# A change to a kernel

A Trainium2 kernel in Tile for eight cores. Each change is traced through the code before it is run; then its result is given, and at the end why.

## The inputs

From the reference program:

~~~python
D_MODEL = 2048
BATCH = 1
SEQ = 512
DEPTH = 1
D_A = D_MODEL // 2
HEAD_SIZE = 64
N_HEADS_A = D_A // HEAD_SIZE
LORA_W = 64
LORA_A = 64
D_B = D_MODEL // 2
CONV_GROUPS = 16
CONV_WIDTH = 3
N_BRANCH = 2
RMS_EPS = 1e-6
GN_EPS = 64e-5
COLS_A = 3 * D_A + LORA_W + LORA_A
OFF_ZA = COLS_A
OFF_B = OFF_ZA + D_A
OFF_GATE = OFF_B + 4 * D_B
N_IN = OFF_GATE + N_BRANCH * D_MODEL
kernel_name = "hybrid_rwkv7_shortconv_gated_merge"
_drawn_inputs = setup_float32
def setup_float32(seed: int = 0) -> dict:
    key = jax.random.key(0)
    ks = jax.random.split(key, 24)
    L, D = DEPTH, D_MODEL
    nrm = lambda k, s, sc: jax.random.normal(k, s, jnp.float32) * sc
    return {
        "x": nrm(ks[0], (BATCH, SEQ, D), 1.0),
        "c": nrm(ks[1], (BATCH, D), 1.0),
        "ada_w": nrm(ks[2], (L, D, 3 * D), 0.5 * D ** -0.5),
        "ada_b": nrm(ks[3], (L, 3 * D), 0.01),
        "pre_gain": 1.0 + nrm(ks[4], (L, D), 0.05),
        "post_gain": 1.0 + nrm(ks[5], (L, D), 0.05),
        "w_in": nrm(ks[6], (L, D, N_IN), D ** -0.5),
        "mu_shift": jax.random.uniform(ks[7], (L, COLS_A), jnp.float32),
        "w0": nrm(ks[8], (L, D_A), 1.0),
        "w2": nrm(ks[9], (L, LORA_W, D_A), 0.5 * LORA_W ** -0.5),
        "a0": nrm(ks[10], (L, D_A), 0.5),
        "a2": nrm(ks[11], (L, LORA_A, D_A), 0.5 * LORA_A ** -0.5),
        "k_k": 0.85 + nrm(ks[12], (L, D_A), 0.05),
        "k_a": 1.0 + nrm(ks[13], (L, D_A), 0.05),
        "r_k": nrm(ks[14], (L, N_HEADS_A, HEAD_SIZE), 0.1),
        "lnx_gain": 1.0 + nrm(ks[15], (L, D_A), 0.05),
        "lnx_bias": nrm(ks[16], (L, D_A), 0.01),
        "conv_w": nrm(ks[17], (L, CONV_WIDTH, D_B), CONV_WIDTH ** -0.5),
        "p_a": nrm(ks[18], (L, D_A, D), D_A ** -0.5),
        "p_b": nrm(ks[19], (L, D_B, D), D_B ** -0.5),
        "w_out": nrm(ks[20], (L, D, D), D ** -0.5),
    }
def setup_float32(seed=0):
    import zlib
    import numpy as np
    out = dict(_drawn_inputs(seed))
    spreads = {}
    factors = {'ada_b': 4.421,
     'post_gain': 3.69,
     'w2': 3.985,
     'k_k': 36.959,
     'k_a': 4.656,
     'lnx_gain': 6.495,
     'lnx_bias': 51.062}
    for name, (base, spread) in spreads.items():
        noise = np.random.default_rng([zlib.crc32(name.encode()), seed]).standard_normal(out[name].shape)
        drawn = base * np.exp(spread * noise) if base else spread * noise
        out[name] = __import__('jax').numpy.asarray(drawn.astype(out[name].dtype))
    for name, factor in factors.items():
        out[name] = (out[name] * factor).astype(out[name].dtype)
    return out
def setup_inputs():
    return {k: jnp.asarray(v).astype(jnp.bfloat16) for k, v in setup_float32(0).items()}
~~~

## The kernel

This version passes the check below. Lines that stand in the diff are not repeated here, as marked.

~~~python
import concourse.bass as bass
from concourse import mybir
BF = mybir.dt.bfloat16
F32 = mybir.dt.float32
ALU = mybir.AluOpType
ACT = mybir.ActivationFunctionType
AX = mybir.AxisListType
KAP = 0.6065306597126334
ALL = ("core_a", "core_b", "hbm")
G = [list(range(8))]
def input_shard_spec():
    s1 = (None, ALL)
    return {
        "x": (None, None, ALL),
        "pre_gain": s1, "post_gain": s1,
        "w0": s1, "a0": s1, "k_k": s1, "k_a": s1,
        "lnx_gain": s1, "lnx_bias": s1,
        "r_k": (None, ALL, None),
        "w2": (None, None, ALL), "a2": (None, None, ALL),
        "conv_w": (None, None, ALL),
        "p_a": (None, None, ALL), "p_b": (None, None, ALL), "w_out": (None, None, ALL),
    }
def kernel(tc, ins, outs):
    nc = tc.nc
# ... lines 25 to 33 stand in the diff
         tc.sbuf_pool(name="cj", bufs=4) as cj, \
         tc.psum_pool(name="pj", bufs=3) as pj, \
         tc.psum_pool(name="sc", bufs=4) as sc, \
         tc.psum_pool(name="sm", bufs=1) as sm, \
         tc.sbuf_pool(name="mr", bufs=2) as mr:
        def t_(shape, dt, name):
            return sb.tile(shape, dt, name=name)
        def f_(name):
            return rf.tile([128, 512], F32, name=name, tag="rf")
        def b_(name):
            return rb.tile([128, 512], BF, name=name, tag="rb")
        TAGS = {"P1": "ta", "P8": "ta", "N4t": "ta", "X3": "ta", "T1": "tb", "T4": "tb", "X1": "tb",
                "T2": "tc", "TD": "tc", "X2": "tc", "P2": "td", "NN": "td", "P4": "te", "N2": "te"}
        def c_(shape, dt, name):
            return cj.tile(shape, dt, name=name, tag=TAGS.get(name[:-1], name[:-1]))
        def pjt():
            return pj.tile([128, 512], F32, name="pjt")
        def sct(shape):
            return sc.tile(shape, F32, name="sct")
        def smt(shape):
            return sm.tile(shape, F32, name="smt")
        SY = nc.sync
        wv = ins["w_in"].rearrange("l (ko p) n -> p (l ko) n", p=128)
        av = ins["ada_w"].rearrange("l (ko p) n -> p (l ko) n", p=128)
        mu, ab = ins["mu_shift"], ins["ada_b"]
        crow = t_([16, 128], BF, "crow")
        arow = t_([10, 128], BF, "arow")
        prow = t_([14, 128], BF, "prow")
        xs = t_([128, 4, 256], BF, "xs")
# ... lines 63 to 77 stand in the diff
        def gated(d):
            if gate[0] is not None:
                tc.add_manual_dep(d.ins, gate[0].ins.name, mybir.DependencyInfo(mybir.DependencyClass.Sync, mybir.DependencyReason.DATA), reason="after gather")
        def ld(o, i):
            gated(SY.dma_start(out=o, in_=i))
        def wload(name, off, n, dst=None, dyn=True):
            W[name] = t_([128, 16, n], BF, "w_" + name) if dst is None else dst
            for kh in range(2):
                ks = slice(kh * 8, kh * 8 + 8)
                ld(W[name][:, ks, :], wv[:, ks, bass.ds(pid * n + off, n)] if dyn else wv[:, ks, off:off + n])
        mhalf = t_([128, 8], F32, "mhalf")
# ... lines 89 to 94 stand in the diff
            P.affine_select(out=o, in_=i, pattern=pat, compare_op=op, fill=0.0, base=base, channel_multiplier=cm)
        ident = t_([128, 128], BF, "ident")
        sel(ident[:], ones[:], [[-1, 128]], ALU.is_equal, 0, 1)
        for i, n in enumerate(["w0", "a0", "k_k", "k_a"]):
            P.dma_start(out=prow[i:i + 1, :], in_=ins[n][:, :])
        P.dma_start(out=prow[4:5, :], in_=ins["r_k"].rearrange("l h n -> l (h n)"))
        one5 = t_([128, 512], BF, "one5")
        V.memset(one5[:], 1.0)
        par = t_([128, 64], F32, "par")
        pr = lambda i: par[:, i:i + 1]
        pp = smt([128, 16])
        T.matmul(pp[:], lhsT=crow[:], rhs=ident[0:16, 0:16], start=True, stop=True)
        cth = t_([128, 16], F32, "cth")
        S.activation(cth[:], pp[:], ACT.Tanh, scale=0.5)
        chalf = t_([128, 16], F32, "chalf")
# ... lines 110 to 124 stand in the diff
            rs = t_([128, n], F32, "ssr" + tag)
            rpow(rs[:], tot[:])
# ... lines 127 to 140 stand in the diff
        pp1 = smt([128, 10])
        T.matmul(pp1[:], lhsT=arow[:], rhs=ident[0:10, 0:10], start=True, stop=True)
        apar = t_([128, 10], F32, "apar")
        V.tensor_copy(apar[:], pp1[:])
        xps = []
        for i in range(2):
            ps = pjt()
            for j in range(4):
                T.matmul(ps[:, j * 128:(j + 1) * 128], lhsT=xs[:, j, i * 128:(i + 1) * 128], rhs=dg[:, j], start=True, stop=True)
            xps.append(ps)
        mod = smt([128, 4])
        first = True
        for q, k0, k1 in ((1, 0, 8), (0, 0, 8), (1, 8, 16), (0, 8, 14), (0, 14, 16)):
                for i in range(2):
                    for k in range(k0, k1):
                        c = 2 * q + i
                        T.matmul(mod[:, c:c + 1], lhsT=ada[:, q, k, i * 128:(i + 1) * 128], rhs=cact[:, k:k + 1],
                                 start=first, stop=(k == 15), skip_group_check=True)
                        first = False
        modb = t_([128, 4], F32, "modb")
# ... lines 161 to 199 stand in the diff
        P.tensor_mul(mLd[:], mL[:], b16f)
        mLo = t_([128, 128], BF, "mLo")
        P.tensor_sub(mLo[:], mL[:], mLd[:])
        b2 = t_([128, 2], BF, "b2")
        P.tensor_copy(b2[:], b64[:, :, 0])
        pp2 = smt([128, 14])
        T.matmul(pp2[:], lhsT=prow[:], rhs=ident[0:14, 0:14], start=True, stop=True)
        par = t_([128, 14], F32, "par")
        V.tensor_copy(par[:], pp2[:])
        pr = lambda i: par[:, i:i + 1]
        dv = t_([128, 12], F32, "dv")
        V.tensor_scalar(out=dv[:, 0:4], in0=par[:, 7:11], scalar1=-1.0, scalar2=1.0, op0=ALU.mult, op1=ALU.add)
        V.tensor_scalar(out=dv[:, 4:6], in0=par[:, 0:2], scalar1=0.5, scalar2=None, op0=ALU.mult)
        V.tensor_scalar(out=dv[:, 6:7], in0=pr(3), scalar1=0.5, scalar2=None, op0=ALU.mult)
        V.tensor_scalar(out=dv[:, 7:8], in0=pr(3), scalar1=-0.5, scalar2=1.0, op0=ALU.mult, op1=ALU.add)
        V.tensor_scalar(out=dv[:, 8:11], in0=par[:, 4:7], scalar1=0.25, scalar2=None, op0=ALU.mult)
        rkm = t_([128, 128], BF, "rkm")
        V.tensor_scalar(out=rkm[:], in0=b64f, scalar1=dv[:, 8:9], scalar2=None, op0=ALU.mult)
        def proj(name, c0=0, t0=0, n=512):
            ps = pj.tile([128, n], F32, name="pjt")
            q = 0
            for i in range(2):
                for r in range(8):
# ... lines 223 to 246 stand in the diff
        wload("cg", OB + 1024, 128)
        wload("hb", OB + 2048, 128)
        wload("zb", OB + 3072, 128)
        wload("bg", OB, 128)
        wload("za", 3200, 128)
        adg = sb.tile([128, 16, 256], BF, name="adg", tag="w2")
        ld(adg[:], av[:, :, bass.ds(pid * 256 + 4096, 256)])
        wload("gb", 8320 + 2048, 256)
        wload("ga", 8320, 256)
        pb_w = t_([128, 8, 256], BF, "pb_w")
        ld(pb_w[:], ins["p_b"].rearrange("l (k p) n -> p (l k) n", p=128))
        pa_w = t_([128, 8, 256], BF, "pa_w")
# ... lines 259 to 293 stand in the diff
        P.memset(E[:, 0:1], 0.0)
        V.tensor_tensor_scan(out=E[:, 1:513], data0=thw[:], data1=one5[:], initial=0.0, op0=ALU.add, op1=ALU.add)
        mid = E[:, 64:513:128]
        midb = mid.unsqueeze(2).to_broadcast([128, 4, 128])
        Fm = f_("Fm")
        V.tensor_tensor(out=r4(Fm[:]), in0=r4(E[:, 1:513]), in1=midb, op=ALU.subtract)
        Fp = f_("Fp")
        P.tensor_tensor(out=r4(Fp[:]), in0=r4(E[:, 0:512]), in1=midb, op=ALU.subtract)
        xneg = f_("xneg")
        S.activation(xneg[:], Fm[:], ACT.Exp, scale=KAP / 2)
        xprv = f_("xprv")
        S.activation(xprv[:], Fp[:], ACT.Exp, scale=-KAP / 2)
        xpos = f_("xpos")
        S.activation(xpos[:], Fm[:], ACT.Exp, scale=-KAP / 2)
# ... lines 308 to 313 stand in the diff
        kk = f_("kk")
        V.tensor_mul(kk[:], kr[:], rn[:])
        AR = t_([128, 4, 2, 128], BF, "AR")
        V.scalar_tensor_tensor(out=AR[:, :, 0, :], in0=r4(kk[:]), scalar=-0.5, in1=r4(xprv[:]), op0=ALU.mult, op1=ALU.mult)
        bb = f_("bb")
        V.scalar_tensor_tensor(out=bb[:], in0=tha[:], scalar=1.0, in1=kk[:], op0=ALU.add, op1=ALU.mult)
        Bc = b_("Bc")
        V.tensor_mul(Bc[:], bb[:], xneg[:])
        fac = f_("fac")
        S.activation(fac[:], tha[:], ACT.Identity, scale=dv[:, 6:7], bias=dv[:, 7:8])
        k2 = f_("k2")
# ... lines 325 to 349 stand in the diff
            n = lambda s: s + str(j)
            js = slice(j * 128, (j + 1) * 128)
            X0 = c_([128, 2, 128], BF, n("X0"))
            tk = t_([128, 3, 128], BF, n("tk"))
            pt = sct([128, 4, 128])
            T.matmul(pt[:, 0], lhsT=AR[:, j, 0, :], rhs=ident[:], start=True, stop=True)
            T.matmul(pt[:, 1], lhsT=Bc[:, js], rhs=ident[:], start=True, stop=True)
            T.matmul(pt[:, 2], lhsT=Kc[:, js], rhs=ident[:], start=True, stop=True)
            T.matmul(pt[:, 3], lhsT=vb[:, js], rhs=ident[:], start=True, stop=True)
            S.copy(tk[:], pt[:, 1:4])
            S.copy(X0[:, :, 0:64], pt[:, 0].rearrange("p (h c) -> p h c", h=2))
            yield
            MB = t_([128, 2, 256], BF, n("MB"))
            MK = t_([128, 2, 256], BF, n("MK"))
            ARj = AR[:, j].rearrange("p a t -> p (a t)")
# ... lines 365 to 377 stand in the diff
            V.tensor_tensor(out=Mo[:], in0=p3[:], in1=mLo[:].unsqueeze(1).to_broadcast([128, 2, 128]), op=ALU.mult)
            P1t = MB[:, :, 0:128]
            yield
            p4 = sct([128, 2, 64])
            for h in range(2):
                T.matmul(p4[:, h], lhsT=MK[:, h, 0:128], rhs=tk[:, 2, 64 * h:64 * h + 64], start=True, stop=True)
            S.copy(X0[:, :, 64:128], p4[:])
            yield
            T1 = c_([128, 2, 128], BF, n("T1"))
            V.tensor_tensor(out=T1[:], in0=P1t, in1=ident2, op=ALU.add)
            def square(Pn, Pt, nm, eng):
                ps = sct([128, 2, 2, 128])
                for h in range(2):
                    T.matmul(ps[:, 0, h], lhsT=Pt[:, h], rhs=Pn[:, h], start=True, stop=True)
                    T.matmul(ps[:, 1, h], lhsT=Pn[:, h], rhs=Pt[:, h], start=True, stop=True)
                o = c_([128, 2, 2, 128], BF, n(nm))
                (S.copy if eng == 0 else V.tensor_copy)(o[:], ps[:])
                return o[:, 0], o[:, 1]
            def one(L, R, nm, eng, addT=None):
                ps = sct([128, 2, R.shape[-1]])
                for h in range(2):
                    T.matmul(ps[:, h], lhsT=L[:, h], rhs=R[:, h], start=True, stop=True)
                o = c_([128, 2, R.shape[-1]], BF, n(nm))
                if addT is not None:
                    V.tensor_tensor(out=o[:], in0=ps[:], in1=addT, op=ALU.add)
                else:
                    (S.copy if eng == 0 else V.tensor_copy)(o[:], ps[:])
                return o[:]
            P2, P2t = square(P1[:], P1t, "P2", 0)
            yield
            P4, P4t = square(P2, P2t, "P4", 0)
            yield
            T2 = one(P2, T1[:], "T2", 1, T1[:])
            yield
            P8 = one(P4t, P4, "P8", 0)
            yield
            T4 = one(P4, T2, "T4", 1, T2)
            yield
            TD = one(P8, T4, "TD", 1, T4)
            yield
            ps = sct([128, 2, 2, 128])
            for h in range(2):
                T.matmul(ps[:, 0, h], lhsT=TD[:, h], rhs=Mo[:, h], start=True, stop=True)
                T.matmul(ps[:, 1, h], lhsT=Mo[:, h], rhs=TD[:, h], start=True, stop=True)
            NN = c_([128, 2, 2, 128], BF, n("NN"))
            S.copy(NN[:], ps[:])
            N1, N1t = NN[:, 0], NN[:, 1]
            yield
            N2, N2t = square(N1, N1t, "N2", 0)
            yield
            N4t = one(N2, N2t, "N4t", 0)
            yield
            X1 = one(TD, X0[:], "X1", 1)
            yield
            X2 = one(N4t, X1, "X2", 1, X1)
            yield
            X3 = one(N2t, X2, "X3", 1, X2)
            yield
            ps = sct([128, 2, 128])
            for h in range(2):
                T.matmul(ps[:, h], lhsT=N1t[:, h], rhs=X3[:, h], start=True, stop=True)
            Xf = t_([128, 2, 2, 64], BF, n("Xf"))
            V.tensor_tensor(out=Xf[:].rearrange("p a h c -> p h a c"), in0=ps[:].rearrange("p h (a c) -> p h a c", a=2), in1=X3.rearrange("p h (a c) -> p h a c", a=2), op=ALU.add)
            yield
            pg = sct([128, 128])
            T.matmul(pg[:], lhsT=Xf[:, 0].rearrange("p h c -> p (h c)"), rhs=tk[:, 0], start=True, stop=True)
            Gt = t_([128, 128], BF, n("Gt"))
            V.tensor_tensor(out=Gt[:], in0=pg[:], in1=b64f, op=ALU.mult)
            yield
            pq = sct([128, 128])
            for h in range(2):
                T.matmul(pq[64 * h:64 * h + 64], lhsT=Xf[:, 0, h], rhs=MB[:, h, 128:256], start=True, stop=True)
            Qt = t_([128, 128], BF, n("Qt"))
            V.tensor_tensor(out=Qt[:], in0=pq[:], in1=AR[:, j, 1, :], op=ALU.add)
            Xq[j] = (Xf, Gt, Qt, MB, MK, tk)
        gens = [scan_tile(j) for j in range(4)]
        live = list(gens)
        while live:
            for g in list(live):
                try:
                    next(g)
                except StopIteration:
                    live.remove(g)
        yt = []
        Sm = None
        for j in range(4):
            Xf, Gt, Qt, MB, MK, tk = Xq[j]
            py = sct([128, 128])
            for h in range(2):
                hs = slice(64 * h, 64 * h + 64)
                T.matmul(py[:, hs], lhsT=MK[:, h, 128:256], rhs=tk[:, 2, hs], start=(h == 0), stop=False, skip_group_check=True)
                T.matmul(py[:, hs], lhsT=MB[:, h, 128:256], rhs=Xf[:, 1, h], start=False, stop=(j == 0 and h == 1), skip_group_check=True)
            if j > 0:
                T.matmul(py[:], lhsT=Qt[:], rhs=Sm[:], start=False, stop=True, skip_group_check=True)
            st6 = c_([128, 2, 6], F32, "st%d" % j)
            mv = t_([128, 2, 2], F32, "mv%d" % j)
            for h in range(2):
                V.bn_stats(out=st6[:, h], in_=py[:, 64 * h:64 * h + 64])
                V.bn_aggr(out=mv[:, h], in_=st6[:, h])
            V.tensor_scalar(out=mv[:, :, 1], in0=mv[:, :, 1], scalar1=64e-5, scalar2=None, op0=ALU.add)
            rv = t_([128, 2], F32, "rv%d" % j)
            rpow(rv[:], mv[:, :, 1])
            yn = t_([128, 128], BF, "yn%d" % j)
            nm = t_([128, 2], F32, "nm%d" % j)
            V.scalar_tensor_tensor(out=nm[:], in0=mv[:, :, 0], scalar=-1.0, in1=rv[:], op0=ALU.mult, op1=ALU.mult)
            for h in range(2):
                hs = slice(64 * h, 64 * h + 64)
                S.activation(yn[:, hs], py[:, hs], ACT.Identity, scale=rv[:, h:h + 1], bias=nm[:, h:h + 1])
            yt.append(yn)
            if j < 3:
                pS = sct([128, 128])
                T.matmul(pS[:], lhsT=tk[:, 0], rhs=Xf[:, 1].rearrange("p h c -> p (h c)"), start=True, stop=False)
                T.matmul(pS[:], lhsT=tk[:, 1], rhs=tk[:, 2], start=False, stop=(j == 0))
                if j > 0:
                    T.matmul(pS[:], lhsT=ident[:], rhs=Sm[:], start=False, stop=False)
                    T.matmul(pS[:], lhsT=Gt[:], rhs=Sm[:], start=False, stop=True)
                Sm = t_([128, 128], BF, "Sm%d" % j)
                V.scalar_tensor_tensor(out=Sm[:], in0=pS[:], scalar=dl[:, j:j + 1], in1=b64f, op0=ALU.mult, op1=ALU.mult)
        PIECES = [(0, 256), (256, 128), (384, 128)]
        u = t_([128, 514], F32, "u")
        P.memset(u[:, 0:2], 0.0)
        ygt = sb.tile([128, 8, 1024], BF, name="ygt", tag="big1")
        mgt = sb.tile([128, 8, 1024], BF, name="mgt", tag="big3")
        mmt = sb.tile([128, 1024], BF, name="mmt", tag="hmm")
        os_ = t_([128, 4, 256], F32, "os")
        sso = t_([128, 4], F32, "sso")
        def silu2(name, t0, n):
            ps = proj(name, 0, t0, n)
            th = f_("th_" + name)
            S.activation(th[:, 0:n], ps[:], ACT.Tanh, scale=0.5)
            o = b_("si_" + name)
            V.scalar_tensor_tensor(out=o[:, 0:n], in0=th[:, 0:n], scalar=1.0, in1=ps[:], op0=ALU.add, op1=ALU.mult)
            return o
        gp = t_([128, 256], F32, "gp")
        def gate_row():
            pgt = smt([128, 2])
            for i in range(2):
                for k in range(16):
                    T.matmul(pgt[:, i:i + 1], lhsT=adg[:, k, i * 128:(i + 1) * 128], rhs=cact[:, k:k + 1], start=(i + k == 0), stop=(k == 15), skip_group_check=True)
            gch = t_([128, 2], F32, "gch")
            V.tensor_add(gch[:], pgt[:], apar[:, 8:10])
            V.tensor_mul(gch[:], gch[:], apar[:, 2:4])
            gd = t_([128, 2, 128], BF, "gd")
            for i in range(2):
                V.tensor_scalar(out=gd[:, i], in0=ident[:], scalar1=gch[:, i:i + 1], scalar2=None, op0=ALU.mult)
            pgp = smt([128, 256])
            T.matmul(pgp[:], lhsT=ones[:], rhs=gd[:].rearrange("p i c -> p (i c)"), start=True, stop=True)
            S.copy(gp[:], pgp[:])
        def conv(t0, n):
            pcg = proj("cg", 0, t0, n)
            cg = f_("cg")
            S.copy(cg[:, 0:n], pcg[:])
            phb = proj("hb", 0, t0, n)
            V.tensor_mul(u[:, 2 + t0:2 + t0 + n], phb[:], cg[:, 0:n])
            c1 = f_("c1")
            S.activation(c1[:, 0:n], u[:, 2 + t0:2 + t0 + n], ACT.Identity, scale=pr(13))
            V.scalar_tensor_tensor(out=c1[:, 0:n], in0=u[:, 1 + t0:1 + t0 + n], scalar=pr(12), in1=c1[:, 0:n], op0=ALU.mult, op1=ALU.add)
            V.scalar_tensor_tensor(out=c1[:, 0:n], in0=u[:, t0:t0 + n], scalar=pr(11), in1=c1[:, 0:n], op0=ALU.mult, op1=ALU.add)
            zb = silu2("zb", t0, n)
            pbg = proj("bg", 0, t0, n)
            V.scalar_tensor_tensor(out=c1[:, 0:n], in0=c1[:, 0:n], scalar=0.25, in1=pbg[:], op0=ALU.mult, op1=ALU.mult)
            yms = []
            for p0, pn in PIECES:
                ym = t_([128, 2, pn], BF, "ym%d" % p0)
                V.tensor_mul(ym[:, 1], c1[:, p0:p0 + pn], zb[:, p0:p0 + pn])
                yms.append(ym)
            return yms, silu2("za", t0, n)
        def ya(t0, n, ym, za):
            pc = sct([128, n])
            for j in range(t0 // 128, (t0 + n) // 128):
                T.matmul(pc[:, j * 128 - t0:(j + 1) * 128 - t0], lhsT=yt[j][:], rhs=ident[:], start=True, stop=True)
            yw = mr.tile([128, n], F32, name="yw", tag="mt")
# ... lines 550 to 556 stand in the diff
                th.append([])
                for i in range(2):
                    ps = proj(g, i * 128, t0, n)
                    tg = t_([128, n], BF, "tg_%s%d_%d" % (g, i, t0))
                    S.activation(tg[:], ps[:], ACT.Tanh, scale=0.5)
                    th[-1].append(tg)
            return th
        def merge(t0, n, th, o):
            mm = mmt[:, 2 * t0:2 * t0 + 2 * n]
            for i in range(2):
                parts = []
                for a, wt, g in ((1, pb_w, th[0][i]), (0, pa_w, th[1][i])):
                    ps = sct([128, n])
                    for r in range(8):
                        T.matmul(ps[:], lhsT=wt[:, r, i * 128:(i + 1) * 128], rhs=ygt[:, r, 2 * t0 + a * n:2 * t0 + (a + 1) * n], start=(r == 0), stop=(r == 7))
                    tmp = mr.tile([128, n], F32, name="mt%d" % a, tag="mt")
# ... lines 573 to 579 stand in the diff
                p0, pn = [p for p in PIECES if p[0] <= j * 128 < p[0] + p[1]][0]
                for k in range(16):
                    r, i = k // 2, k % 2
                    c = 2 * p0 + i * pn + j * 128 - p0
                    T.matmul(ps[:], lhsT=mgt[:, r, c:c + 128], rhs=wo[:, k], start=(k == 0), stop=(k == 15))
# ... lines 585 to 599 stand in the diff
        for (t0, n), ym in zip(PIECES, yms):
            ya(t0, n, ym, za)
        th1 = gates(256, 256)
# ... lines 603 to 608 stand in the diff
        finish(256, 256)
~~~

## The check

Each version is built for the chip and then run in the instruction-level simulator with its race detector on. The run must end, and the outputs must be finite and agree with the reference within bounds. A version can fail by a data race, a semaphore race, a deadlock, NaN or inf, wrong values, a read of memory that it has not written, or a refusal by the build. The simulator fills memory that was never written with NaN and refuses most reads of bytes that still belong to an earlier tile. Tile gives a tile its slot at its first write; tiles of one tag take their slots in the order in which the code first writes them, while other ready work may be reordered; a deadlock over slots is found when the kernel is built. The race detector takes semaphore waits and drains, with what follows from them, as order. Queue order serves between TensorE's matmuls and transposes, except in the row-tile case below; on another engine it does not order a compute instruction's write after an earlier compute instruction's read, whatever the distance. It also counts as data races, when nothing orders them, two engines on one PSUM bank and 32-partition quadrant, reads included; two matmuls from different row tiles of one tiling mode into one bank and quadrant; and two Pool instructions in which different Q7 cores both read or both write the same 16 partitions, the cores being counted from each operand's start partition. A wait on an engine's compute instruction covers its earlier compute instructions. Most reads of SBUF or PSUM bytes last written under another tensor's name are refused, padding included.

## Change 1, to the kernel above

~~~diff
--- before.py
+++ after.py
@@ -25,9 +25,7 @@
     out = outs[0]
     V, S, P, T = nc.vector, nc.scalar, nc.gpsimd, nc.tensor
     pid = nc.sync.partition_id()
-    pidg = nc.gpsimd.partition_id()
     pidv = nc.vector.partition_id()
-    pids = nc.scalar.partition_id()
     with tc.sbuf_pool(name="sb", bufs=1) as sb, \
          tc.sbuf_pool(name="rf", bufs=11) as rf, \
          tc.sbuf_pool(name="rb", bufs=8) as rb, \
@@ -63,15 +61,19 @@
         ada = sb.tile([128, 2, 16, 256], BF, name="ada", tag="big1")
         l2 = t_([128, 128], BF, "l2")
         S.dma_start(out=xs[:], in_=ins["x"].rearrange("b (j p) d -> p (b j) d", p=128))
-        S.dma_start(out=crow[:], in_=ins["c"].rearrange("b (k p) -> (b k) p", p=128))
+        SY.dma_start(out=crow[:], in_=ins["c"].rearrange("b (k p) -> (b k) p", p=128))
         def adal(q, k0, k1):
             return SY.dma_start(out=ada[:, q, k0:k1], in_=av[:, k0:k1, bass.ds(pid * 256 + q * 2048, 256)])
         adal(1, 0, 8)
         adal(0, 0, 8)
         for q in range(3):
-            S.dma_start(out=arow[4 + 2 * q:6 + 2 * q, :], in_=ab[:, bass.ds(pids * 256 + q * 2048, 256)].rearrange("l (i p) -> (l i) p", p=128))
-        S.dma_start(out=arow[0:2, :], in_=ins["pre_gain"].rearrange("l (i p) -> (l i) p", p=128))
-        S.dma_start(out=arow[2:4, :], in_=ins["post_gain"].rearrange("l (i p) -> (l i) p", p=128))
+            SY.dma_start(out=arow[4 + 2 * q:6 + 2 * q, :], in_=ab[:, bass.ds(pid * 256 + q * 2048, 256)].rearrange("l (i p) -> (l i) p", p=128))
+        SY.dma_start(out=arow[0:2, :], in_=ins["pre_gain"].rearrange("l (i p) -> (l i) p", p=128))
+        SY.dma_start(out=arow[2:4, :], in_=ins["post_gain"].rearrange("l (i p) -> (l i) p", p=128))
+        SY.dma_start(out=prow[7:10, :], in_=mu[:, 0:3072].rearrange("l (s c) -> (l s) c", s=3)[:, bass.ds(pid * 128, 128)])
+        warm = t_([128, 1], F32, "warm")
+        V.memset(warm[:], 0.0)
+        S.activation(warm[:], warm[:], ACT.Tanh)
         W = {}
         gate = [None]
         wlk = sb.tile([128, 4, 16, 128], BF, name="wlk", tag="big3")
@@ -89,6 +91,9 @@
         P.memset(mhalf[:], -0.5)
         def rpow(o, i):
             P.tensor_tensor(out=o, in0=i, in1=mhalf[:, 0:i.shape[-1]], op=ALU.pow)
+        tab = t_([128, 8], F32, "tab")
+        V.memset(tab[:], 1.0)
+        V.memset(tab[:, 0:1], 0.0)
         ones = t_([128, 128], BF, "ones")
         V.memset(ones[:], 1.0)
         def sel(o, i, pat, op, base, cm):
@@ -110,15 +115,37 @@
         V.tensor_scalar(out=chalf[:], in0=pp[:], scalar1=0.5, scalar2=None, op0=ALU.mult)
         cact = t_([128, 16], BF, "cact")
         V.scalar_tensor_tensor(out=cact[:], in0=cth[:], scalar=1.0, in1=chalf[:], op0=ALU.add, op1=ALU.mult)
-        def allgather(dst, src, pat="R p f -> S p R f"):
-            with tc.collective(replica_groups=G, shared_outs=[dst], sems=1) as cc:
-                (recv,) = cc.sems
-                inc = cc.remote_dma_broadcast_einops(dst, src, remote_sem=recv, repeat=pat)
-                cc.wait_inc(recv, inc, acquire=[dst])
-        def ss_exchange(ss, tag):
+        mU = t_([128, 2, 256], BF, "mU")
+        sel(mU[:, 1, 0:128], ones[:], [[1, 128]], ALU.is_gt, 0, -1)
+        sel(mU[:, 1, 128:256], ones[:], [[1, 128]], ALU.is_ge, 0, -1)
+        mL = t_([128, 128], BF, "mL")
+        sel(mL[:], ones[:], [[-1, 128]], ALU.is_gt, 0, 1)
+        def blockmask(o, i, b):
+            n = 128 // b
+            sel(o, i, [[-b, n], [0, b]], ALU.is_ge, 0, 1)
+            sel(o, o, [[b, n], [0, b]], ALU.is_ge, b - 1, -1)
+        b16 = t_([128, 8, 16], BF, "b16")
+        blockmask(b16[:], ones[:].rearrange("p (n b) -> p n b", b=16), 16)
+        b16f = b16[:].rearrange("p n b -> p (n b)")
+        b64 = t_([128, 2, 64], BF, "b64")
+        blockmask(b64[:], ones[:].rearrange("p (n b) -> p n b", b=64), 64)
+        b64f = b64[:].rearrange("p n b -> p (n b)")
+        class Gather:
+            def __init__(self, dsts):
+                self.dsts = dsts
+                self.cm = tc.collective(replica_groups=G, shared_outs=dsts, sems=len(dsts))
+                self.cc = self.cm.__enter__()
+                self.n = 0
+            def __call__(self, dst, src):
+                cc, sem = self.cc, self.cc.sems[self.n]
+                self.n += 1
+                inc = cc.remote_dma_broadcast_einops(dst, src, remote_sem=sem, repeat="R p f -> S p R f")
+                cc.wait_inc(sem, inc, acquire=[dst])
+                if self.n == len(self.dsts):
+                    self.cm.__exit__(None, None, None)
+        def ss_exchange(ag, g, ss, tag):
             n = ss.shape[-1]
-            g = t_([128, 8, n], F32, "ssg" + tag)
-            allgather(g[:], ss)
+            ag(g[:], ss)
             tot = t_([128, n], F32, "sst" + tag)
             V.tensor_reduce(out=tot[:], in_=g[:].rearrange("p r f -> p f r"), axis=AX.X, op=ALU.add)
             V.tensor_scalar(out=tot[:], in0=tot[:], scalar1=1.0 / 2048, scalar2=1e-6, op0=ALU.mult, op1=ALU.add)
@@ -127,14 +154,22 @@
             return rs
         ssx = t_([128, 4], F32, "ssx")
         junk = t_([128, 256], BF, "junk")
-        for j in (0, 2, 3):
+        for j in (0, 2):
             S.activation(junk[:], xs[:, j], ACT.Square, accum_out=ssx[:, j:j + 1])
         junk2 = t_([128, 256], BF, "junk2")
-        gate[0] = V.scalar_tensor_tensor(out=junk2[:], in0=xs[:, 1], scalar=1.0, in1=xs[:, 1], op0=ALU.mult, op1=ALU.mult, accum_out=ssx[:, 1:2])
+        for j in (1, 3):
+            gate[0] = V.scalar_tensor_tensor(out=junk2[:], in0=xs[:, j], scalar=1.0, in1=xs[:, j], op0=ALU.mult, op1=ALU.mult, accum_out=ssx[:, j:j + 1])
         for q, k0, k1 in ((1, 8, 16), (0, 8, 14), (0, 14, 16)):
             gated(adal(q, k0, k1))
         wload("l", 3072, 128, wlk[:, 0], False)
-        rsx = ss_exchange(ssx[:], "x")
+        hflat = sb.tile([128, 8200], BF, name="hT", tag="big2")
+        hT = [hflat[:, 8 + 4096 * i:8 + 4096 * i + 4096].rearrange("p (r t) -> p r t", r=8) for i in range(2)]
+        hTp = [hflat[:, 7 + 4096 * i:7 + 4096 * i + 4096].rearrange("p (r t) -> p r t", r=8) for i in range(2)]
+        P.memset(hflat[:, 0:8], 0.0)
+        ssg = t_([128, 8, 4], F32, "ssgx")
+        lg = t_([128, 8, 64], BF, "lg")
+        ag = Gather([ssg[:], hT[0], hT[1], lg[:]])
+        rsx = ss_exchange(ag, ssg, ssx[:], "x")
         dg = t_([128, 4, 128], BF, "dg")
         for j in range(4):
             V.tensor_scalar(out=dg[:, j], in0=ident[:], scalar1=rsx[:, j:j + 1], scalar2=None, op0=ALU.mult)
@@ -161,39 +196,18 @@
         V.tensor_add(modb[:], mod[:], apar[:, 4:8])
         V.scalar_tensor_tensor(out=modb[:, 2:4], in0=modb[:, 2:4], scalar=1.0, in1=apar[:, 0:2], op0=ALU.add, op1=ALU.mult)
         hm = sb.tile([128, 2, 512], BF, name="hm", tag="hmm")
-        hTt = sb.tile([128, 2, 8, 512], BF, name="hT", tag="big2")
-        hT = [hTt[:, i] for i in range(2)]
         for i in range(2):
             S.activation(hm[:, i, 0:256], xps[i][:, 0:256], ACT.Identity, scale=modb[:, 2 + i:3 + i], bias=modb[:, i:i + 1])
             gate[0] = V.tensor_scalar(out=hm[:, i, 256:512], in0=xps[i][:, 256:512], scalar1=modb[:, 2 + i:3 + i], scalar2=modb[:, i:i + 1], op0=ALU.mult, op1=ALU.add)
-        with tc.collective(replica_groups=G, shared_outs=[hT[0], hT[1]], sems=2) as cc:
-            for i in range(2):
-                inc = cc.remote_dma_broadcast_einops(hT[i], hm[:, i], remote_sem=cc.sems[i], repeat="R p f -> S p R f")
-            for i in range(2):
-                cc.wait_inc(cc.sems[i], inc, acquire=[hT[i]])
+        for i in range(2):
+            ag(hT[i], hm[:, i])
         wload("k", 1024, 128, wlk[:, 1])
         P.dma_start(out=prow[5:6, :], in_=ins["lnx_gain"][:, :])
         P.dma_start(out=prow[6:7, :], in_=ins["lnx_bias"][:, :])
-        P.dma_start(out=prow[7:10, :], in_=mu[:, 0:3072].rearrange("l (s c) -> (l s) c", s=3)[:, bass.ds(pidg * 128, 128)])
         P.dma_start(out=prow[10:11, :], in_=mu[:, 3072:3200])
         P.dma_start(out=prow[11:14, :], in_=ins["conv_w"].rearrange("l w c -> (l w) c"))
         P.dma_start(out=l2[0:64, :], in_=ins["w2"].rearrange("l k c -> (l k) c"))
         P.dma_start(out=l2[64:128, :], in_=ins["a2"].rearrange("l k c -> (l k) c"))
-        mU = t_([128, 2, 256], BF, "mU")
-        sel(mU[:, 1, 0:128], ones[:], [[1, 128]], ALU.is_gt, 0, -1)
-        sel(mU[:, 1, 128:256], ones[:], [[1, 128]], ALU.is_ge, 0, -1)
-        mL = t_([128, 128], BF, "mL")
-        sel(mL[:], ones[:], [[-1, 128]], ALU.is_gt, 0, 1)
-        def blockmask(o, i, b):
-            n = 128 // b
-            sel(o, i, [[-b, n], [0, b]], ALU.is_ge, 0, 1)
-            sel(o, o, [[b, n], [0, b]], ALU.is_ge, b - 1, -1)
-        b16 = t_([128, 8, 16], BF, "b16")
-        blockmask(b16[:], ones[:].rearrange("p (n b) -> p n b", b=16), 16)
-        b16f = b16[:].rearrange("p n b -> p (n b)")
-        b64 = t_([128, 2, 64], BF, "b64")
-        blockmask(b64[:], ones[:].rearrange("p (n b) -> p n b", b=64), 64)
-        b64f = b64[:].rearrange("p n b -> p (n b)")
         P.tensor_mul(mU[:, 0, 0:128], mU[:, 1, 0:128], b16f)
         P.tensor_copy(mU[:, 0, 128:256], mU[:, 1, 128:256])
         mLd = t_([128, 128], BF, "mLd")
@@ -223,24 +237,29 @@
                     T.matmul(ps[:], lhsT=W[name][:, 2 * r + i, c0:c0 + 128], rhs=hT[i][:, r, t0:t0 + n], start=(q == 0), stop=(q == 15))
                     q += 1
             return ps
-        def shifted(name, mi):
-            ps = proj(name)
+        def shifted(name, mi, ps=None, new=f_):
+            if ps is None:
+                ps = proj(name)
             tmp = f_("tmp_" + name)
             S.activation(tmp[:], ps[:], ACT.Identity, scale=dv[:, mi:mi + 1])
-            o = f_("sh_" + name)
+            o = new("sh_" + name)
             V.tensor_copy(o[:, 0:1], tmp[:, 0:1])
             V.scalar_tensor_tensor(out=o[:, 1:512], in0=ps[:, 0:511], scalar=pr(7 + mi), in1=tmp[:, 1:512], op0=ALU.mult, op1=ALU.add)
             return o
         r4 = lambda ap: ap.rearrange("p (j t) -> p j t", j=4)
-        hl = t_([128, 2, 8, 64], BF, "hl")
+        hl = t_([128, 2, 8, 65], BF, "hl")
         for i in range(2):
-            V.tensor_copy(hl[:, i], hT[i][:, :, bass.ds(pidv * 64, 64)])
-        psl = smt([128, 64])
+            V.tensor_scalar(out=hl[:, i, :, 0:1], in0=hTp[i][:, :, bass.ds(pidv * 64, 1)], scalar1=tab[:, bass.ds(pidv, 1)], scalar2=None, op0=ALU.mult)
+            V.tensor_copy(hl[:, i, :, 1:65], hT[i][:, :, bass.ds(pidv * 64, 64)])
+        psl = smt([128, 65])
         for i in range(2):
             for r in range(8):
                 T.matmul(psl[:], lhsT=W["l"][:, 2 * r + i, :], rhs=hl[:, i, r], start=(i + r == 0), stop=(i + r == 8))
+        ltm = t_([128, 64], F32, "ltm")
+        S.activation(ltm[:], psl[:, 1:65], ACT.Identity, scale=dv[:, 3:4])
         lmy = t_([128, 64], BF, "lmy")
-        gate[0] = S.copy(lmy[:], psl[:])
+        V.scalar_tensor_tensor(out=lmy[:], in0=psl[:, 0:64], scalar=pr(10), in1=ltm[:], op0=ALU.mult, op1=ALU.add)
+        gate[0] = S.activation(lmy[0:64], lmy[0:64], ACT.Tanh)
         wload("r", 0, 128, wlk[:, 2])
         wload("v", 2048, 128, wlk[:, 3])
         OB = 4224
@@ -259,35 +278,15 @@
         ld(pa_w[:], ins["p_a"].rearrange("l (k p) n -> p (l k) n", p=128))
         wo = sb.tile([128, 16, 256], BF, name="wo", tag="w2")
         ld(wo[:], ins["w_out"].rearrange("l (k p) n -> p (l k) n", p=128))
-        lg = t_([128, 8, 64], BF, "lg")
-        allgather(lg[:], lmy[:])
+        ag(lg[:], lmy[:])
         lgf = lg[:].rearrange("p r t -> p (r t)")
-        kx = shifted("k", 1)
-        kr = f_("kr")
-        S.activation(kr[:], kx[:], ACT.Identity, scale=pr(2))
-        ksq = b_("ksq")
-        S.activation(ksq[:], kr[:], ACT.Square)
-        lo = f_("lo")
-        S.activation(lo[:], lgf, ACT.Identity, scale=dv[:, 3:4])
-        V.scalar_tensor_tensor(out=lo[:, 1:512], in0=lgf[:, 0:511], scalar=pr(10), in1=lo[:, 1:512], op0=ALU.mult, op1=ALU.add)
-        lt = b_("lt")
-        S.activation(lt[0:64], lo[0:64], ACT.Tanh)
-        S.copy(lt[64:128], lo[64:128])
-        pn = smt([128, 4, 2])
-        for j in range(4):
-            T.matmul(pn[:, j], lhsT=ksq[:, j * 128:(j + 1) * 128], rhs=b2[:], start=True, stop=True)
-        rn8 = t_([128, 8], F32, "rn8")
-        V.tensor_scalar(out=rn8[:], in0=pn[:].rearrange("p a b -> p (a b)"), scalar1=1e-24, scalar2=None, op0=ALU.max)
-        rnb = t_([128, 8], BF, "rnb")
-        rpow(rnb[:], rn8[:])
-        rnx = b_("rnx")
-        V.tensor_copy(rnx[:].rearrange("p (a c) -> p a c", c=64), rnb[:].unsqueeze(2).to_broadcast([128, 8, 64]))
+        psk = proj("k")
         psz = sct([128, 512])
-        T.matmul(psz[:], lhsT=l2[0:64], rhs=lt[0:64], start=True, stop=True)
+        T.matmul(psz[:], lhsT=l2[0:64], rhs=lgf[0:64], start=True, stop=True)
         thw = f_("thw")
         S.activation(thw[:], psz[:], ACT.Tanh, scale=0.5, bias=dv[:, 4:5])
         psa = sct([128, 512])
-        T.matmul(psa[:], lhsT=l2[64:128], rhs=lt[64:128], start=True, stop=True)
+        T.matmul(psa[:], lhsT=l2[64:128], rhs=lgf[64:128], start=True, stop=True)
         tha = f_("tha")
         S.activation(tha[:], psa[:], ACT.Tanh, scale=0.5, bias=dv[:, 5:6])
         E = t_([128, 513], F32, "E")
@@ -308,6 +307,20 @@
         dl = t_([128, 4], F32, "dl")
         V.tensor_sub(dl[:, 0:3], E[:, 192:513:128], E[:, 64:448:128])
         S.activation(dl[:, 0:3], dl[:, 0:3], ACT.Exp, scale=-KAP / 2)
+        kx = shifted("k", 1, psk)
+        kr = f_("kr")
+        S.activation(kr[:], kx[:], ACT.Identity, scale=pr(2))
+        ksq = b_("ksq")
+        S.activation(ksq[:], kr[:], ACT.Square)
+        pn = smt([128, 4, 2])
+        for j in range(4):
+            T.matmul(pn[:, j], lhsT=ksq[:, j * 128:(j + 1) * 128], rhs=b2[:], start=True, stop=True)
+        rn8 = t_([128, 8], F32, "rn8")
+        V.tensor_scalar(out=rn8[:], in0=pn[:].rearrange("p a b -> p (a b)"), scalar1=1e-24, scalar2=None, op0=ALU.max)
+        rnb = t_([128, 8], BF, "rnb")
+        rpow(rnb[:], rn8[:])
+        rnx = b_("rnx")
+        V.tensor_copy(rnx[:].rearrange("p (a c) -> p a c", c=64), rnb[:].unsqueeze(2).to_broadcast([128, 8, 64]))
         rn = sct([128, 512])
         for j in range(4):
             T.matmul(rn[:, j * 128:(j + 1) * 128], lhsT=rnx[:, j * 128:(j + 1) * 128], rhs=ident[:], start=True, stop=True)
@@ -325,25 +338,15 @@
         V.tensor_mul(k2[:], kx[:], fac[:])
         Kc = b_("Kc")
         V.tensor_mul(Kc[:], k2[:], xneg[:])
-        Bp = t_([128, 4, 2, 128], BF, "Bp")
-        Kp = t_([128, 4, 2, 128], BF, "Kp")
-        P.memset(Bp[:], 0.0)
-        P.memset(Kp[:], 0.0)
-        for h in range(2):
-            hs = slice(64 * h, 64 * h + 64)
-            S.copy(Bp[hs, :, h, :], r4(Bc[hs]))
-            S.copy(Kp[hs, :, h, :], r4(Kc[hs]))
         rx = shifted("r", 0)
         V.tensor_mul(AR[:, :, 1, :], r4(rx[:]), r4(xpos[:]))
-        vx = shifted("v", 2)
-        vb = b_("vb")
-        S.copy(vb[:], vx[:])
+        vb = shifted("v", 2, None, b_)
         rkb = b_("rkb")
         P.tensor_mul(rkb[:], rx[:], k2[:])
         pbn = pjt()
         T.matmul(pbn[:], lhsT=rkm[:], rhs=rkb[:], start=True, stop=True)
         bonT = t_([128, 512], BF, "bonT")
-        V.tensor_tensor(out=bonT[:], in0=pbn[:], in1=vx[:], op=ALU.mult)
+        V.tensor_tensor(out=bonT[:], in0=pbn[:], in1=vb[:], op=ALU.mult)
         ident2 = ident[:].unsqueeze(1).to_broadcast([128, 2, 128])
         Xq = {}
         def scan_tile(j):
@@ -365,13 +368,16 @@
             p1 = sct([128, 2, 256])
             p2 = sct([128, 2, 256])
             for h in range(2):
-                T.matmul(p1[:, h], lhsT=Bp[:, j, h], rhs=ARj, start=True, stop=True)
-                T.matmul(p2[:, h], lhsT=Kp[:, j, h], rhs=ARj, start=True, stop=True)
+                hs = slice(64 * h, 64 * h + 64)
+                T.matmul(p1[:, h], lhsT=Bc[hs, js], rhs=ARj[hs], start=True, stop=True)
+                T.matmul(p2[:, h], lhsT=Kc[hs, js], rhs=ARj[hs], start=True, stop=True)
             V.tensor_tensor(out=MB[:], in0=p1[:], in1=mU[:, 0:1, :].to_broadcast([128, 2, 256]), op=ALU.mult)
             V.tensor_tensor(out=MK[:], in0=p2[:], in1=mU[:, 1:2, :].to_broadcast([128, 2, 256]), op=ALU.mult)
             yield
             p3 = sct([128, 2, 128])
-            T.matmul(p3[:].rearrange("p h t -> p (h t)"), lhsT=AR[:, j, 0, :], rhs=Bp[:, j].rearrange("p h t -> p (h t)"), start=True, stop=True)
+            for h in range(2):
+                hs = slice(64 * h, 64 * h + 64)
+                T.matmul(p3[:, h], lhsT=AR[hs, j, 0, :], rhs=Bc[hs, js], start=True, stop=True)
             P1 = c_([128, 2, 128], BF, n("P1"))
             Mo = c_([128, 2, 128], BF, n("Mo"))
             V.tensor_tensor(out=P1[:], in0=p3[:], in1=mLd[:].unsqueeze(1).to_broadcast([128, 2, 128]), op=ALU.mult)
@@ -550,7 +556,7 @@
             V.scalar_tensor_tensor(out=yw[:], in0=pc[:], scalar=dv[:, 9:10], in1=bonT[:, t0:t0 + n], op0=ALU.mult, op1=ALU.add)
             V.scalar_tensor_tensor(out=ym[:, 0], in0=yw[:], scalar=dv[:, 10:11], in1=za[:, t0:t0 + n], op0=ALU.add, op1=ALU.mult)
             yg = ygt[:, :, 2 * t0:2 * t0 + 2 * n]
-            allgather(yg, ym[:].rearrange("p a t -> p (a t)"))
+            agt(yg, ym[:].rearrange("p a t -> p (a t)"))
         def gates(t0, n):
             th = []
             for g in ("gb", "ga"):
@@ -573,7 +579,7 @@
                     V.scalar_tensor_tensor(out=tmp[:, 0:n], in0=g[:, o:o + n], scalar=1.0, in1=ps[:], op0=ALU.add, op1=ALU.mult)
                     parts.append(tmp)
                 V.tensor_add(mm[:, i * n:(i + 1) * n], parts[0][:, 0:n], parts[1][:, 0:n])
-            allgather(mgt[:, :, 2 * t0:2 * t0 + 2 * n], mm)
+            agt(mgt[:, :, 2 * t0:2 * t0 + 2 * n], mm)
         def outp(t0, n):
             for j in range(t0 // 128, (t0 + n) // 128):
                 ps = sct([128, 256])
@@ -585,15 +591,17 @@
                 S.activation(junk[:], ps[:], ACT.Square, accum_out=sso[:, j:j + 1])
                 V.tensor_tensor(out=os_[:, j], in0=ps[:], in1=gp[:], op=ALU.mult)
         res = sb.tile([128, 4, 256], BF, name="res", tag="xr")
-        rg = sb.tile([128, 8, 1024], BF, name="rg", tag="big2")
+        rg = sb.tile([128, 8200], BF, name="rg", tag="big2")[:, 8:8200].rearrange("p (r f) -> p r f", r=8)
         def finish(t0, n):
             j0, j1 = t0 // 128, (t0 + n) // 128
-            rso = ss_exchange(sso[:, j0:j1], "o%d" % t0)
+            sg = sgs[t0]
+            rso = ss_exchange(agf, sg, sso[:, j0:j1], "o%d" % t0)
             for j in range(j0, j1):
                 V.scalar_tensor_tensor(out=res[:, j], in0=os_[:, j], scalar=rso[:, j - j0:j - j0 + 1], in1=xs[:, j], op0=ALU.mult, op1=ALU.add)
-            allgather(rg[:, :, 2 * t0:2 * t0 + 2 * n], res[:, j0:j1].rearrange("p j c -> p (j c)"))
+            agf(rg[:, :, 2 * t0:2 * t0 + 2 * n], res[:, j0:j1].rearrange("p j c -> p (j c)"))
             for j in range(j0, j1):
                 SY.dma_start(out=out[0, j * 128:(j + 1) * 128, :].rearrange("p (r c) -> p r c", r=8), in_=rg[:, :, j * 256:(j + 1) * 256])
+        agt = Gather([t[:, :, 2 * t0:2 * t0 + 2 * n] for t in (ygt, mgt) for t0, n in PIECES])
         yms, za = conv(0, 512)
         th0 = gates(0, 256)
         gate_row()
@@ -603,6 +611,9 @@
         merge(0, 256, th0, 0)
         merge(256, 128, th1, 0)
         merge(384, 128, th1, 128)
+        FIN = [(0, 256), (256, 256)]
+        sgs = {t0: t_([128, 8, n // 128], F32, "ssg%d" % t0) for t0, n in FIN}
+        agf = Gather([v for t0, n in FIN for v in (sgs[t0][:], rg[:, :, 2 * t0:2 * t0 + 2 * n])])
         outp(0, 256)
         finish(0, 256)
         outp(256, 256)
~~~

### Trace

1. Hunks in order.
 - `pidg` and `pids` go.
 - `crow`, `arow` and `prow[7:10]` loads move to `SY`; `warm` [128,1] is added.
 - `tab` [128,8] is added.
 - Masks `mU`, `mL`, `b16`, `b64` move up; `allgather` becomes class `Gather`, with one semaphore per destination.
 - The squares of column 3 move from ScalarE to VectorE; `hflat` [128,8200] in tag "big2" replaces `hTt`.
 - `hT` broadcasts go through `ag`.
 - `shifted` takes `ps` and `new`; `hl` becomes 65 wide; shift and tanh for the lora rows move before the gather.
 - `lgf` feeds `psz` and `psa`; the `k` chain moves after `dl`.
 - `Bp` and `Kp` go; `vb` comes from `shifted`.
 - `p1`, `p2`, `p3` are built from 64-partition operands.
 - `agt`, `agf`, `sgs` and the `rg` view change the tail.

2. Early loads. `arow[4 + 2 * q:6 + 2 * q]` with q=0,1,2 fills rows 4..9, and the two gains fill rows 0..3, so all 10 rows are written before `pp1`. `prow` rows 0..4 come from the loop and `r_k`, 5, 6, 10 and 11..13 from Pool DMAs, 7..9 now from `SY`: 14 rows, complete. `warm` is memset before ScalarE reads it. These close.

3. Column 0 of `hl`. `hTp[i]` starts at 7+4096i. For i=0, r=0, pid 0 it reads column 7, memset to zero by `P.memset(hflat[:, 0:8], 0.0)`. For i=0, r=1 it reads 519, the last token of r=0, which is finite, and `tab[:, 0:1]` is 0, so the product is 0. For i=1, r=0, pid 0 it reads 4103, the end of `hT[0]`, also gathered data. For pid 3, r=0, i=0 it reads 7+192=199, which is token 191, just before 192. For pid 7, i=1, r=7 it reads 4103+3584+448=8135, below 8200. Do any bytes stay unwritten? Columns 0..7 are memset and 8..8199 are two gathers of 4096, so no. bf16 at odd columns is aligned to its 2-byte element, which the Trainium skill's SBUF page accepts.

4. Lora algebra. Before, `lo = dv3*l[t] + pr10*l[t-1]` over the gathered row. Now `ltm` takes `psl[:, 1:65]` times `dv[:, 3:4]`, and `lmy` adds `psl[:, 0:64]*pr(10)`; Tanh goes on partitions 0..63 only. At t=0 the previous value is zero, as before. The PSUM group in `psl` is 65*4=260 bytes, one bank, start only at i+r=0 and stop at i+r=8 (also (0,8) never occurs; (1,7) ends it). Values agree apart from rounding.

5. `Gather` counts. `ag` has four destinations: `ssg`, `hT[0]`, `hT[1]`, `lg`, called once, twice, once: 4, so it exits. `agt` has 3 `ygt` and 3 `mgt` views; `ya` runs for three pieces and `merge` for three: 6. The order of the list is `ygt` pieces then `mgt` pieces, and semaphores are taken by call number, one each. `agf` has `sgs[0]`, `rg` 0..511, `sgs[256]`, `rg` 512..1023; `finish` calls twice each: 4. Within one `Gather` each semaphore has one broadcast and one wait, so no wait can be met by the increments of another call of that `Gather`. `rg` takes "big2" after the last `hT` projections in `gates(256, 256)`, before which no `rg` write is coded.

6. Lifetimes. `psk` is kept in one of three `pj` slots until `shifted("k", 1, psk)`; `psz` and `psa` use `sct`, so nothing between waits on a `pj` slot. `vb` holds an `rb` slot of eight; `ksq`, `rnx`, `Bc`, `Kc`, `vb`, `rkb` make six. Removing `Bp` and `Kp` frees 4096 bytes per partition against small additions. Is there a slot cycle? None appears.

7. `psz` and `psa`: contraction on partitions 0..63 and 64..127, so two row tiles. They write separate `sct` tiles, each `[128, 512]` F32 = 2048 bytes, one bank each. Two live tiles do not share a bank, so this pair closes.

8. `p1` and `p2` in `scan_tile`. The lines are `T.matmul(p1[:, h], lhsT=Bc[hs, js], rhs=ARj[hs], start=True, stop=True)` and the same with `Kc` into `p2`. `p1` is [128,2,256] F32: 2*256*4 = 2048 bytes, exactly one bank. For h=0, `hs` is 0..63: row tile 0, output bytes 0..1023 on partitions 0..127. For h=1, `hs` is 64..127: row tile 64, bytes 1024..2047, the same four quadrants. The queue for j=0 is p1/h0, p2/h0, p1/h1, p2/h1. The removed code used `Bp[:, j, h]`, zero-padded to all 128 partitions, so both were one full-height tile and queue order was enough.

9. Does something order p1/h0 before p1/h1? Both read `Bc` and `ARj`, ready before either; neither reads the other's output; VectorE reads `p1` only after both. p2/h0 between them is in row tile 0 and carries no wait for the array to finish. The Trainium skill's PSUM page says different row tiles may not access one bank at the same time and that software must synchronise them, with `PSUM_COLLISION` or silently wrong sums otherwise. Both matmuls have K=64 and M=128, so the tiling mode is one. Tile gives two TensorE instructions queue order only, which does not serve across row tiles. Disjoint columns do not help, since the rule goes by bank and quadrant. The collision stays open.

10. `p3` repeats it: `T.matmul(p3[:, h], lhsT=AR[hs, j, 0, :], rhs=Bc[hs, js], ...)`, [128,2,128] F32 = 1024 bytes in one bank, h=0 and h=1 adjacent in the queue, formerly one full-height matmul. `p2` likewise. Each of the four `scan_tile` generators has all three pairs.

11. Weighing. The index arithmetic, gather counts and slots hold on the printed lines. The row-tile writes into one bank and quadrant are present on every schedule, in the first tile's `p1` already, with no wait between. No earlier refusal is visible. The forecast is a data race reported on the `p1` pair.

Verdict before the run: it fails with a data race (chance of passing: 5 in 100).

### Result

The version failed with a data race.

~~~text
concourse.bass_interp.WorkerRaceCondition: Worker process crashed during simulation: 1 (exit code 1), 2 (exit code 1), 3 (exit code 1), 4 (exit code 1), 5 (exit code 1), 6 (exit code 1), 7 (exit code 1), 8 (exit code 1)
Worker 1 raised bass_rust.PsumBankConflict: PSUM bank conflict (core 0): PE WRITE(sct_559) and the earlier PE WRITE(sct_559) both use PSUM bank 4, partitions 0-31, and nothing orders them: the earlier instruction is PE instruction #342 and engine PE is only synchronized with PE instructions through #328. PSUM collision: two Tensor Engine matmuls from different row tiles (stationary operands at SBUF partitions 0 and 64, tiling mode 64x128) write the same PSUM bank quadrant (partitions 0-127 and 0-127) without ordering. The PE array runs different row tiles of one tiling mode concurrently; on tr [cut]
Prior Instruction I-561 :  PE Matmult wait:S[Activation_88]>=22 out=[dt.float32@sct_559_set:[[512, 128], [1, 256]]] in=[dt.bfloat16@AR_458_set:[[1024, 64], [1, 256]], dt.bfloat16@Bc_462_set:[[512, 64], [1, 128]]] start_tensor_calc=True stop_tensor_calc=True tile_size=(64, 128) tile_position=(0, 0) ldweights=False  layer=timed_kernel
Current Instruction I-563 :  PE Matmult out=[dt.float32@sct_559_set+256:[[512, 128], [1, 256]]] in=[dt.bfloat16@AR_458_set+65536:[[1024, 64], [1, 256]], dt.bfloat16@Bc_462_set+32768:[[512, 64], [1, 128]]] start_tensor_calc=True stop_tensor_calc=True tile_size=(64, 128) tile_position=(64, 0) ldweights=False  update:S[PE_88]+=5 layer=timed_kernel
Prior Instruction Traceback:
File "kernel.py", line 464, in kernel
next(g)
File "kernel.py", line 372, in scan_tile
T.matmul(p1[:, h], lhsT=Bc[hs, js], rhs=ARj[hs], start=True, stop=True)
~~~

## Trying a fix

Steps 8 to 10 found this fault: instructions I-561 and I-563 are the h=0 and h=1 matmuls into `p1`, here sct_559 in PSUM bank 4, from row tiles at partitions 0 and 64. The repair must give each row tile its own bank, in `p2` and `p3` too.

~~~diff
--- before.py
+++ after.py
@@ -366,21 +366,20 @@
             MK = t_([128, 2, 256], BF, n("MK"))
             ARj = AR[:, j].rearrange("p a t -> p (a t)")
-            p1 = sct([128, 2, 256])
-            p2 = sct([128, 2, 256])
             for h in range(2):
                 hs = slice(64 * h, 64 * h + 64)
-                T.matmul(p1[:, h], lhsT=Bc[hs, js], rhs=ARj[hs], start=True, stop=True)
-                T.matmul(p2[:, h], lhsT=Kc[hs, js], rhs=ARj[hs], start=True, stop=True)
-            V.tensor_tensor(out=MB[:], in0=p1[:], in1=mU[:, 0:1, :].to_broadcast([128, 2, 256]), op=ALU.mult)
-            V.tensor_tensor(out=MK[:], in0=p2[:], in1=mU[:, 1:2, :].to_broadcast([128, 2, 256]), op=ALU.mult)
-            yield
-            p3 = sct([128, 2, 128])
-            for h in range(2):
-                hs = slice(64 * h, 64 * h + 64)
-                T.matmul(p3[:, h], lhsT=AR[hs, j, 0, :], rhs=Bc[hs, js], start=True, stop=True)
+                p12 = sct([128, 2, 256])
+                T.matmul(p12[:, 0], lhsT=Bc[hs, js], rhs=ARj[hs], start=True, stop=True)
+                T.matmul(p12[:, 1], lhsT=Kc[hs, js], rhs=ARj[hs], start=True, stop=True)
+                V.tensor_tensor(out=MB[:, h], in0=p12[:, 0], in1=mU[:, 0], op=ALU.mult)
+                V.tensor_tensor(out=MK[:, h], in0=p12[:, 1], in1=mU[:, 1], op=ALU.mult)
+            yield
             P1 = c_([128, 2, 128], BF, n("P1"))
             Mo = c_([128, 2, 128], BF, n("Mo"))
-            V.tensor_tensor(out=P1[:], in0=p3[:], in1=mLd[:].unsqueeze(1).to_broadcast([128, 2, 128]), op=ALU.mult)
-            V.tensor_tensor(out=Mo[:], in0=p3[:], in1=mLo[:].unsqueeze(1).to_broadcast([128, 2, 128]), op=ALU.mult)
+            for h in range(2):
+                hs = slice(64 * h, 64 * h + 64)
+                p3 = sct([128, 128])
+                T.matmul(p3[:], lhsT=AR[hs, j, 0, :], rhs=Bc[hs, js], start=True, stop=True)
+                V.tensor_tensor(out=P1[:, h], in0=p3[:], in1=mLd[:], op=ALU.mult)
+                V.tensor_tensor(out=Mo[:, h], in0=p3[:], in1=mLo[:], op=ALU.mult)
             P1t = MB[:, :, 0:128]
             yield
~~~

Each `sct` tile now receives matmuls from one row tile only, and two live tiles never share a bank. A reused slot waits for its VectorE readers, which follow the earlier matmuls. `p12` still needs two tiles per scan tile; `p3` needs two instead of one, through the same four slots, and each is read before later code needs it, so no slot cycle is expected. A fault hidden in the later gathers is the remaining risk. Chance of passing: 87 in 100.

The patched version passed the check.

The run confirms that one `sct` tile per head for `p12` and for `p3` ends the conflict, and the check reports no second fault behind it; the patched version was not run on a chip. The patch cures the fault and keeps the 64-partition operands. It gives up the two-head VectorE reads: eight instructions per `scan_tile` instead of four. The `p3` hunk was not tested alone. "must give each row tile its own bank" is too strong: a wait between the matmuls would also order them.

## Why change 1 failed

The deciding rule, on the Trainium skill's PSUM page, is that different row tiles of one tiling mode may not write one bank and quadrant unordered; queue order does not serve. Before the change, the zero-padded `Bp[:, j, h]` and `Kp[:, j, h]` used all 128 partitions, and so did the operands of `p3`, so no second row tile wrote `p1`, `p2` or `p3`.

A run on a chip could be harmed: that page gives measured error 1004 for such writes at 4 or more fp32 columns per matmul, and these have 256.

The trace in hindsight. Step 9 decided it, on the layout worked out in step 8; both hold.

The same slip in `p2` and `p3`, named in step 10, was not run to a report of its own. The patched version has neither: each h takes its own `sct` tile.

The points closed in steps 2 to 7 (row loads, `hTp` column, `Gather` counts, slots, `psz` and `psa`) lie outside the patched lines, and the patched version passed the check with them unchanged.

To carry over. When a change replaces full-height stationary operands by slices of fewer partitions, check for each PSUM tile whether matmuls from different row tiles, here start partitions 0 and 64, write the same bank and quadrant with nothing but queue order between them; disjoint columns do not help.
